# A change to a kernel

A Trainium2 kernel in raw Bass. Each change is traced through the code before it is run; then its result is given, and at the end why.

## The inputs

From the reference program:

~~~python
D_MODEL = 1024
BATCH = 1
SEQ = 1024
DEPTH = 1
MEM_LEN = 256
EXPAND = 2
D_MIX = EXPAND * D_MODEL
GLA_HEADS = 4
GLA_HEAD_K = 128
GLA_HEAD_V = 256
GLA_KEY_WIDTH = GLA_HEADS * GLA_HEAD_K
GLA_VAL_WIDTH = GLA_HEADS * GLA_HEAD_V
GLA_LOWRANK = 16
GLA_GATE_TAU = 16.0
HGRN_HEADS = 4
HGRN_HEAD_DIM = 128
HGRN_WIDTH = HGRN_HEADS * HGRN_HEAD_DIM
LB_FLOOR = 1e-30
XATTN_HEADS = 4
XATTN_HEAD_DIM = 128
XATTN_WIDTH = XATTN_HEADS * XATTN_HEAD_DIM
SPLIT_SIZES = (GLA_KEY_WIDTH, GLA_KEY_WIDTH, GLA_VAL_WIDTH, GLA_LOWRANK,
               HGRN_WIDTH, HGRN_WIDTH, HGRN_WIDTH,
               XATTN_WIDTH,
               D_MIX)
D_IN_PROJ = 6160
CHUNK = 16
NORM_EPS = 1e-6
PLE_DIM = 256
CHUNK_2 = 128
A_GROUPS = 8
A_GROUP_DIM = D_MODEL // A_GROUPS
A_WIDTH = A_GROUPS * A_GROUP_DIM
B_HEADS = 8
B_QK_DIM = 64
B_V_DIM = 2 * B_QK_DIM
B_QK_WIDTH = B_HEADS * 2 * B_QK_DIM
B_WIDTH = B_HEADS * B_V_DIM
Q_BLOCK = 128
ROPE_THETA = 10000.0
LN_EPS = 1e-5
RMS_EPS = 1e-5
def setup_inputs(seed=0):
    out = dict(first_inputs(seed))
    for name, value in second_inputs(seed + 1).items():
        if name != "x":
            out[name + "_2"] = value
    return out
def setup_inputs(seed=0):
    import zlib
    import numpy as np
    out = dict(_drawn_inputs(seed))
    spreads = {}
    factors = {'gla_b_gate': 3.449,
     'a_ln_g_2': 35.718,
     'a_ln_b_2': 64.0,
     'a_b_s_2': 8.0,
     'b_lam_q1_2': 3.693,
     'b_lam_k1_2': 8.0,
     'b_lam_q2_2': 64.0,
     'b_lam_k2_2': 64.0,
     'b_subln_g_2': 8.0}
    for name, (base, spread) in spreads.items():
        noise = np.random.default_rng([zlib.crc32(name.encode()), seed]).standard_normal(out[name].shape)
        drawn = base * np.exp(spread * noise) if base else spread * noise
        out[name] = __import__('jax').numpy.asarray(drawn.astype(out[name].dtype))
    for name, factor in factors.items():
        out[name] = (out[name] * factor).astype(out[name].dtype)
    return out
~~~

## The kernel

This version passes the check below. Parts that the changes do not touch are left out, as marked.

~~~python
from contextlib import ExitStack
import concourse.bass as bass
import concourse.mybir as mybir
import numpy as np
F32 = mybir.dt.float32
F32R = mybir.dt.float32r
I32 = mybir.dt.int32
ACT = mybir.ActivationFunctionType
ALU = mybir.AluOpType
AX = mybir.AxisListType
P = 128
TOK = 1024
# ... lines 13 to 15 left out
HALF = 512
# ... lines 17 to 27 left out
UNIT = 2 * P
UNITS = TOK // UNIT
FIRST = 4
BLK = P // 2
# ... lines 32 to 51 left out
def build(nc, I, out):
# ... lines 53 to 67 left out
    with ctx:
# ... lines 69 to 72 left out
        ident = sb("ident", [P, P])
# ... lines 74 to 78 left out
        norm_half = sb("norm_half", [P, 4])
# ... lines 80 to 109 left out
        with ExitStack() as own:
# ... lines 111 to 116 left out
            rZ = sb("rec_z", [P, UNITS, LEVELS + 2, UNIT], F32, own)
# ... lines 118 to 122 left out
            ron = sb("rec_on", [P, 2, 2 * P], F32, own)
            rjunk = sb("rec_junk", [P, 2 * P], F32, own)
            rmx = sb("rec_mx", [P, 2, HALF], F32, own)
# ... lines 126 to 191 left out
        def bank(n, count=1):
# ... lines 193 to 196 left out
        ps_6, ps_7 = bank(6)[:, 0, :], bank(7)[:, 0, :]
# ... lines 198 to 203 left out
        def give_credits(eng, engine):
            for s, credit in credits.get(engine, []):
                eng.sem_inc(s, credit)
# ... lines 207 to 225 left out
        def phase_end(eng, n):
            eng.drain().then_inc(phase, 1)
            eng.wait_ge(phase, 5 * n)
# ... lines 229 to 275 left out
        def load_pair(sp, pair):
            for b in range(2):
                row = pair * (2 * P) + b * P
                sp.wait_ge(w_split, pair * 2 + (b + 1))
                sp.dma_start(w_raw[:, b, :, :].rearrange("p k n -> p (k n)"),
                             I["weights"][bass.ds(row if isinstance(pair, int) else sp.snap(row), P), :]
# ... lines 282 to 286 left out
        def gemm_sp(sp, segs):
            with sp.Fori(segs[0].first // 2 + 1, min((segs[-1].first + segs[-1].n) // 2 + 1, TOTAL_BLOCKS // 2)) as pair:
                load_pair(sp, pair)
# ... lines 290 to 301 left out
        PARTS = 4
        def gemm_part(pe, s, it, b, i, part, filled=None):
# ... lines 304 to 366 left out
        class Beside:
# ... lines 368 to 371 left out
            def products(self, pe, it, slot, filled=None):
                for n in range(self.cuts[slot], self.cuts[slot + 1]):
                    pair, b, i, part = n // (8 * PARTS), n // (4 * PARTS) % 2, n // PARTS % 4, n % PARTS
                    gemm_part(pe, self.segs[pair], it, b, i, part, filled if n < 4 * PARTS else None)
# ... lines 376 to 448 left out
        def all_stored(eng, segs):
            for n in range(SLOTS):
                eng.wait_ge(stored[n], 16 * (segs[-1].u_end + 1))
        def all_products(eng, segs):
            eng.wait_ge(tile_done, 4 * (segs[-1].first + segs[-1].n) + 8)
        def first_products(eng, segs):
            eng.wait_ge(tile_done, 4 * (segs[-1].first + segs[-1].n) + 7)
# ... lines 456 to 462 left out
        def p0_sp(sp):
            sp.dma_start(mem_in[:], I["mem"].rearrange("(t p) d -> p t d", p=P)).then_inc(mem_ld, 16)
            for to, of in ((ident, "ident"), (cols, "cols"), (causal, "causal")):
# ... lines 466 to 520 left out
        def memory_out(dve, n):
            dve.wait_ge(mem_prod, n + 1)
            of = ps_6 if n % 2 == 0 else ps_7
# ... lines 524 to 546 left out
        def bounds_dve(dve):
            nc.vector.tensor_scalar(norm_half[:], cols[:, GLAN:GLAN + 4], 0.5, None, ALU.mult)
# ... lines 549 to 565 left out
        def memory_product(pe, n):
# ... lines 567 to 570 left out
            o = (ps_6 if n % 2 == 0 else ps_7)[:, 0:MEM]
# ... lines 572 to 577 left out
        def p0_pe(pe):
            pe.wait_ge(consts_in, 48)
            pe.wait_ge(scaled, MT)
            for k in range(KT):
                if k >= 4:
                    pe.wait_ge(mem_ev, k - 3)
                for t in range(MT):
                    last = nc.tensor.transpose(ps_fill[k % 4][:, t * P:(t + 1) * P],
                                               mem_in[:, t, k * P:(k + 1) * P], ident[:])
# ... lines 587 to 596 left out
        def fill_transposes(pe, x, n0, ready, before, halves_=range(2)):
            for n in range(halves_[0] * KT, (halves_[-1] + 1) * KT):
                fill_transpose(pe, x, n0, ready, before, n)
        def fill_transpose(pe, x, n0, ready, before, n):
# ... lines 601 to 605 left out
            for j in range(CH):
                last = nc.tensor.transpose(ps_fill[n % 4][:, j * P:(j + 1) * P],
                                           x[:, CH * h + j, k * P:(k + 1) * P], ident[:])
# ... lines 609 to 705 left out
        def gate_inputs(act, pair):
            for h in (2 * pair, 2 * pair + 1):
                act.wait_ge(z_prod, h + 1)
                if pair:
# ... lines 710 to 712 left out
        def gate_logs(act, pair, part):
            d = 4 * pair
            for h in range(2):
# ... lines 716 to 721 left out
                else:
                    act.wait_ge(g_dve, d + h + 3)
                    head = 2 * pair + h
# ... lines 725 to 790 left out
        r_in_b, r_in_qk, r_in_v = [[sem(f"{n}{h}") for h in range(2)] for n in ("r_in_b", "r_in_qk", "r_in_v")]
        r_b, r_D, r_E = (sem(n) for n in ("r_b", "r_D", "r_E"))
        r_Z, r_Zs, r_sc, r_kt = sem("r_Z"), sem("r_Zs"), sem("r_sc"), sem("r_kt")
        r_kTe = credited("r_kTe", "act", 1)
        r_kv = credited("r_kv", "pe", 1)
        r_S = credited("r_S", "dve", 7)
# ... lines 797 to 799 left out
        r_o = credited("r_o", "pe", 8)
# ... lines 801 to 803 left out
        r_mx = credited("r_mx", "dve", 1)
# ... lines 805 to 813 left out
        def every_head(eng, body):
            for head in range(2 * HEADS):
                body(eng, head, gla if head < HEADS else hgrn,
# ... lines 817 to 835 left out
        def load_qk(sp, row, mixer, h):
            for to, of in ((rq, mixer.q), (rk, mixer.k)):
                sp.dma_start(to[:, half(h)], of[bass.ds(row, P), half(h)]).then_inc(r_in_qk[h], 16)
# ... lines 839 to 864 left out
        def store_mixed(sp, head, mixer, h):
            rows = mixed(sp, head, mixer)
            sp.dma_start(mixT[:, half(h)][rows, :].rearrange("(v p) n -> p v n", p=P), rmx[:, 0:mixer.nv, :]).then_inc(r_st, 16)
# ... lines 868 to 881 left out
        def first_pool(pool):
            for u in range(2):
                operands(pool, 0, gla, u)
# ... lines 885 to 895 left out
        def head_sp(sp, head, mixer, after):
            block_of_head(sp, head, 0)
            if after:
                row = row_of(sp, head + 1)
                sp.wait_ge(r_E, head * 16 + 8)
# ... lines 901 to 903 left out
                load_qk(sp, row, after, 0)
                sp.wait_ge(r_E, head * 16 + 16)
                load_gates(sp, head + 1, 1)
                sp.wait_ge(r_o, head * 8 + (4 + 8))
                value_stored(sp, head + 1)
                load_values(sp, head + 1, after, 0)
            sp.wait_ge(r_mx, head * 8 + (4 + 1))
            store_mixed(sp, head, mixer, 0)
            block_of_head(sp, head, 1)
            if after:
                gate_stored(sp, head + 1)
                load_gate(sp, head + 1, after, 0)
                sp.wait_ge(r_o, head * 8 + (7 + 8))
                load_qk(sp, row, after, 1)
                sp.wait_ge(r_o, head * 8 + (8 + 8))
                load_values(sp, head + 1, after, 1)
            if not after:
                sp.wait_ge(r_st, 16 * (2 * HEADS + 1))
                fill_load(sp, mix_slots, mixT[0:D, :], FILLED0, range(3))
                sp.wait_ge(gate_silu, 2 * 2 * HEADS)
                fill_load(sp, mix_slots, mixT[0:D, :], FILLED0, range(3, 4))
                sp.wait_ge(r_o, head * 8 + (6 + 8))
                sp.dma_start(cmk[:].rearrange("p h m -> p (h m)"), mk_dram).then_inc(c_mem, 16)
                block_stored(sp, REC_BLOCKS - 3)
                cross_queries(sp, 0)
                sp.wait_ge(r_R, head * 8 + (8 + 1))
                sp.dma_start(X[:, :, 0:HALF], I["x"].rearrange("(t p) d -> p t d", p=P)[:, :, 0:HALF]).then_inc(x_in, 16)
                sp.wait_ge(r_o, head * 8 + (8 + 8))
                sp.dma_start(cmv[:].rearrange("p t n -> p (t n)"), mv_dram).then_inc(c_values, 16)
                block_stored(sp, REC_BLOCKS - 2)
                cross_gates(sp, 0)
                fill_load(sp, mix_slots, mixT[0:D, :], FILLED0, range(4, 7))
            sp.wait_ge(r_mx, head * 8 + (8 + 1))
            if after:
                load_gate(sp, head + 1, after, 1)
            store_mixed(sp, head, mixer, 1)
        def block_halves(ap, s):
            v = ap.rearrange("p (n a s) -> p n a s", a=2, s=s)
            return v[:, :, 0, :], v[:, :, 1, :]
        def unit_tokens(u):
            return slice(u * UNIT, (u + 1) * UNIT)
        def part_levels(part):
            return range(FIRST) if part == 0 else range(FIRST, LEVELS)
        def ahead(head, mixer, after, n):
            return (head, mixer, n // 2, n % 2) if n < 2 * UNITS else (head + 1, after, n // 2 - UNITS, n % 2)
        def exponents(dve, head, mixer, u, part):
            here = unit_tokens(u)
            if part == 0:
                dve.wait_ge(r_in_b[u // 2], head * 16 + 16)
                nc.vector.tensor_tensor_scan(rb[:, here], reset[:], rb[:, here], 0.0, ALU.mult, ALU.add).then_inc(r_b, 1)
                dve.wait_ge(r_b, head * 4 + (u + 1))
                dve.wait_ge(r_o, head * 8 + (2 * u + 2))
            for j in part_levels(part):
                s = P >> (j + 1)
                d1, d2 = block_halves(rZ[:, u, j, :], s)
                b1, b2 = block_halves(rb[:, here], s)
                mid = b1[:, :, s - 1:s].broadcast_to([P, UNIT // (2 * s), s])
                nc.vector.tensor_tensor(d1, mid, b1, ALU.subtract)
                last = nc.vector.tensor_tensor(d2, b2, mid, ALU.subtract)
            if part == 1:
                b3 = rb[:, here].rearrange("p (c n) -> p c n", n=P)
                last = nc.vector.tensor_tensor(rZ[:, u, KS, :].rearrange("p (c n) -> p c n", n=P),
                                               b3[:, :, P - 1:P].broadcast_to([P, 2, P]), b3, ALU.subtract)
            last.then_inc(r_D, 1)
            if part == 1:
                dve.wait_ge(r_in_qk[u // 2], head * 32 + 32)
                dve.wait_ge(r_E, head * 16 + (4 * u + 2))
                nc.vector.tensor_tensor(rZ[:, u, QS, :], rZ[:, u, QS, :], rq[:, here], ALU.mult).then_inc(r_Q, 1)
        def decays(act, head, mixer, u, part):
            here = unit_tokens(u)
            act.wait_ge(r_D, head * 8 + (2 * u + part + 1))
            z = rZ[:, u, 0:FIRST, :] if part == 0 else rZ[:, u, FIRST:KS + 1, :]
            nc.scalar.activation(z, z, ACT.Exp, scale=mixer.scale).then_inc(r_E, 1)
            if part == 0:
                nc.scalar.activation(rZ[:, u, QS, :], rb[:, here], ACT.Exp, scale=mixer.scale).then_inc(r_E, 1)
                ends = rb[:, here].rearrange("p (c n) -> p c n", n=P)[:, :, P - 1]
                act.wait_ge(r_S, head * 7 + min(2 * u + 2, 7))
                nc.scalar.activation(rdec[:, 2 * u:2 * u + 2], ends, ACT.Exp, scale=mixer.scale).then_inc(r_E, 1)
        def operands(pool, head, mixer, u):
            here = unit_tokens(u)
            pool.wait_ge(r_in_qk[u // 2], head * 32 + 32)
            pool.wait_ge(r_E, head * 16 + (4 * u + 1))
            level_operands(pool, u, here, 0).then_inc(r_Z, 1)
        def short_operands(dve, head, mixer, u):
            here = unit_tokens(u)
            dve.wait_ge(r_E, head * 16 + (4 * u + 4))
            level_operands(dve, u, here, 1)
            dve.tensor_tensor(rZ[:, u, KS, :], rZ[:, u, KS, :], rk[:, here], ALU.mult).then_inc(r_Zs, 1)
        def level_operands(eng, u, here, part):
            for j in part_levels(part):
                s = P >> (j + 1)
                z1, z2 = block_halves(rZ[:, u, j, :], s)
                k1, _ = block_halves(rk[:, here], s)
                _, q2 = block_halves(rq[:, here], s)
                eng.tensor_tensor(z1, z1, k1, ALU.mult)
                last = eng.tensor_tensor(z2, z2, q2, ALU.mult)
            return last
        def p2_pool(pool):
            every_head(pool, head_pool_rec)
        def head_pool_rec(pool, head, mixer, after):
            for c in range(NT):
                if c % 2 == 0 and (after or c + 4 < 2 * UNITS):
                    operands(pool, *ahead(head, mixer, after, c + 4)[:3])
                pool.wait_ge(r_ss, head * 8 + (c + 1))
                root(pool, small[:, 8 + c:9 + c], small[:, c:c + 1], E1, r_rs, head * 16 + (2 * c + 1))
        def low_after(dve, tile):
            if tile % 4 == 3:
                n = REC_AT + tile // 4 + 2
                split_low(dve, n // 2, n % 2)
        def p2_dve(dve):
            exponents(dve, 0, gla, 2, 0)
            dve.wait_ge(g_st, 16 * 2 * HEADS)
            every_head(dve, head_dve_rec)
        def head_dve_rec(dve, head, mixer, after):
            w = mixer.nv * P
            for c in range(NT):
                then = (head, c + 1) if c < NT - 1 else (head + 1, 0) if after else None
                if c % 2 == 0 and (after or c + 3 < 2 * UNITS):
                    short_operands(dve, *ahead(head, mixer, after, c + 3)[:3])
                if after or c + 5 < 2 * UNITS:
                    exponents(dve, *ahead(head, mixer, after, c + 5))
                if then:
                    rec_mask(dve, *then)
                if c % CH == 1:
                    gate_product(dve, head, mixer, c // CH)
                if c >= 2:
                    gated(dve, head, mixer, c - 2)
                if not then:
                    fill_low(dve, mix_slots, FILLED0, range(3))
                if then:
                    rec_sum(dve, *then)
                if c < NT - 1:
                    dve.wait_ge(r_kv, head * 7 + (c + 2))
                    dve.wait_ge(r_o, head * 8 + (c + 1 + 8))
                    if c == 0:
                        nc.vector.tensor_copy(rS[:, 0:w], ps_kv[:, 0:w]).then_inc(r_S, 1)
                    else:
                        nc.vector.scalar_tensor_tensor(rS[:, 0:w], rS[:, 0:w], rdec[:, c:c + 1], ps_kv[:, 0:w],
                                                       ALU.mult, ALU.add).then_inc(r_S, 1)
                if then:
                    rec_place(dve, *then)
                if head or c:
                    for n in rec_tiles_of(head - (c == 0), (c - 1) % NT):
                        low_after(dve, n)
                else:
                    split_low(dve, REC_AT // 2, 1)
            if not after:
                fill_low(dve, mix_slots, FILLED0, range(3, 4))
            gated(dve, head, mixer, NT - 2)
            gated(dve, head, mixer, NT - 1)
        def rec_mask(dve, head, c):
            dve.wait_ge(r_sc, head * 8 + (c + 1))
            dve.wait_ge(r_R, head * 8 + (c + 1))
            nc.vector.tensor_tensor(rM, ps_a[:, c % 2, :].rearrange("p (l n) -> p l n", n=BLK), lmask[:],
                                    ALU.mult).then_inc(r_M, 1)
        def rec_sum(dve, head, c):
            dve.wait_ge(r_M, head * 8 + (c + 3))
            nc.vector.tensor_reduce(rC[:], rM[:, 0:LEVELS].rearrange("p l n -> p n l"), AX.X, ALU.add).then_inc(r_C, 1)
        def rec_place(dve, head, c):
            dve.wait_ge(r_C, head * 8 + (c + 1))
            dve.wait_ge(r_o, head * 8 + (c - 1 + 8))
            nc.vector.tensor_scalar(rsc[:, c % 2, 0:BLK], rC[:], upper[:, 0:1], None, ALU.mult)
            nc.vector.scalar_tensor_tensor(rsc[:, c % 2, BLK:P], rC[:], upper[:, 1:2], rM[:, LEVELS, :], ALU.mult,
                                           ALU.add).then_inc(r_R, 1)
        def gated(dve, head, mixer, c):
            if c % CH == 0:
                dve.wait_ge(gate_silu, head * 2 + c // CH + 1)
                dve.wait_ge(r_st, head * 32 + 16 * (c // CH + 1))
            dve.wait_ge(r_F, head * 8 + (c + 1 + 2))
            tok = slice(c % CH * P, (c % CH + 1) * P)
            for v in range(mixer.nv):
                n = v if mixer is gla else HGN - GLAN
                last = nc.vector.scalar_tensor_tensor(rmx[:, v, tok], ps_7[:, v * P:(v + 1) * P], norm_half[:, n:n + 1],
                                                      rgt[:, c // CH, v, tok], ALU.mult, ALU.mult)
            last.then_inc(r_mx, 1)
        def gate_tanh(act, head, mixer, h):
            act.wait_ge(r_in_g[h], head * 16 + 16)
            if head or h:
                act.wait_ge(gate_silu, head * 2 + h)
            nc.scalar.activation(rth[:, 0:mixer.nv, :], rgt[:, h, 0:mixer.nv, :], ACT.Tanh, scale=0.5).then_inc(gate_th, 1)
        def gate_product(dve, head, mixer, h):
            g = rgt[:, h, 0:mixer.nv, :]
            dve.wait_ge(gate_th, head * 2 + h + 1)
            nc.vector.scalar_tensor_tensor(g, rth[:, 0:mixer.nv, :], 1.0, g, ALU.add, ALU.mult).then_inc(gate_silu, 1)
        def p2_act(act):
            every_head(act, head_act_rec)
        def head_act_rec(act, head, mixer, after):
            w = mixer.nv * P
            for c in range(NT):
                if c + 1 < NT - 1:
                    rec_keys(act, head, c + 1)
                    if head == 0 and c == 0:
                        decays(act, 0, gla, 2, 0)
                elif c == NT - 1 and after:
                    rec_keys(act, head + 1, 0)
                if c:
                    normed(act, head, mixer, c - 1)
                act.wait_ge(r_o, head * 8 + (c + 1 + 8))
                nc.scalar.activation(rjunk[:, 0:w], r_banks[c % 2][:, 0:w], ACT.Square, scale=w ** -0.5,
                                     accum_out=small[:, c:c + 1]).then_inc(r_ss, 1)
                if after or c + 5 < 2 * UNITS:
                    decays(act, *ahead(head, mixer, after, c + 5))
                if c % CH == 0:
                    gate_tanh(act, head, mixer, c // CH)
                if c < NT - 1:
                    beside_results(act, head, c)
                if not after and c == NT - 2:
                    act.wait_ge(tile_done, 4 * (gemm_rec[-1].first + 2) + 7)
                    fill_high(act, mix_slots, 0, range(3))
            if not after:
                fill_high(act, mix_slots, 0, range(3, 4))
            normed(act, head, mixer, NT - 1)
            if after:
                beside_results(act, head, NT - 1)
            else:
                evacuate(act, *rec_tile(REC_BLOCKS * 4 - 1))
        def beside_results(act, head, c):
            for n in rec_tiles_of(head, c):
                evacuate(act, *rec_tile(n))
                if n % 4 == 3:
                    split_high(act, *rec_block(n // 4))
        def normed(act, head, mixer, c):
            w = mixer.nv * P
            act.wait_ge(r_rs, head * 16 + (2 * c + 2))
            act.wait_ge(r_F, head * 8 + (c + 1))
            nc.scalar.activation(ron[:, c % 2, 0:w], r_banks[c % 2][:, 0:w], ACT.Copy,
                                 scale=small[:, 8 + c:9 + c]).then_inc(r_on, 1)
        def rec_keys(act, head, c):
            act.wait_ge(r_kt, head * 7 + (c + 1))
            act.wait_ge(r_kv, head * 7 + (max(c - 1, 0) + 1))
            nc.scalar.activation(rkT[:, c % 2, :], ps_keys, ACT.Copy).then_inc(r_kTe, 1)
        def p2_pe(pe):
            rec_products(pe, 0, 0)
            every_head(pe, head_pe_rec)
        def head_pe_rec(pe, head, mixer, after):
            w = mixer.nv * P
            for c in range(NT):
                u, tok = c // 2, slice(c % 2 * P, (c % 2 + 1) * P)
                if c < NT - 1:
                    rec_products(pe, head, c + 1)
                elif after:
                    rec_products(pe, head + 1, 0)
                beside_chunk(pe, head, c, range(REC_PARTS - 1))
                if c < NT - 1:
                    if c % CH == 0:
                        pe.wait_ge(r_in_v[c // CH], head * 16 + 16)
                    pe.wait_ge(r_kTe, head * 7 + min(c + 3, NT))
                    pe.wait_ge(r_S, head * 7 + (c + 7))
                    nc.tensor.matmul(ps_kv[:, 0:w], rkT[:, c % 2, :], rv[:, c, 0:w], start=True, stop=True).then_inc(r_kv, 1)
                pe.wait_ge(r_on, head * 8 + (c + 1))
                o = r_banks[c % 2][:, 0:w]
                if c:
                    pe.wait_ge(r_S, head * 7 + (c + 7))
                    pe.wait_ge(r_Q, head * 4 + (u + 1))
                    nc.tensor.matmul(o, rZ[:, u, QS, tok], rS[:, 0:w], start=True, stop=False)
                pe.wait_ge(r_R, head * 8 + (c + 2))
                nc.tensor.matmul(o, rsc[:, c % 2, :], rv[:, c, 0:w], start=(c == 0), stop=True).then_inc(r_o, 1)
                beside_chunk(pe, head, c, range(REC_PARTS - 1, REC_PARTS))
                if c:
                    rec_turn(pe, head, mixer, c - 1)
            if not after:
                cross_scores(pe, 0, 0, 0)
            rec_turn(pe, head, mixer, NT - 1)
        def rec_turn(pe, head, mixer, c):
            pe.wait_ge(r_on, head * 8 + (c + 3))
            pe.wait_ge(r_mx, head * 8 + (c + 1))
            for v in range(mixer.nv):
                last = nc.tensor.transpose(ps_7[:, v * P:(v + 1) * P], ron[:, c % 2, v * P:(v + 1) * P], ident[:])
            last.then_inc(r_F, 1)
        def rec_products(pe, head, c):
            u, tok = c // 2, slice(c % 2 * P, (c % 2 + 1) * P)
            if c % 2 == 0:
                pe.wait_ge(r_Z, head * 4 + (u + 1))
                pe.wait_ge(r_Zs, head * 4 + (u + 1))
            pe.wait_ge(r_M, head * 8 + (c + 1))
            to = ps_a[:, c % 2, :].rearrange("p (l n) -> p l n", n=BLK)
            z = rZ[:, u, 0, tok]
            nc.tensor.matmul(to[:, LEVELS, :], z, z[:, BLK:P], start=True, stop=True)
            for j in range(1, LEVELS):
                for b in range(2):
                    rows = slice(b * BLK, (b + 1) * BLK)
                    z = rZ[:, u, j, tok][:, rows]
                    nc.tensor.matmul(to[rows, j - 1, :], z, z, start=True, stop=True)
            for b in range(2):
                rows = slice(b * BLK, (b + 1) * BLK)
                here = slice(c * P + b * BLK, c * P + (b + 1) * BLK)
                last = nc.tensor.matmul(to[rows, LEVELS - 1, :], rk[:, here], rq[:, here], start=True, stop=True)
            last.then_inc(r_sc, 1)
            if c < NT - 1:
                pe.wait_ge(r_kTe, head * 7 + (c + 1))
                pe.wait_ge(r_S, head * 7 + (max(c, 1) + 6))
                nc.tensor.transpose(ps_keys, rZ[:, u, KS, tok], ident[:]).then_inc(r_kt, 1)
        c_in, c_mem = [sem("c_in0"), sem("c_in1")], sem("c_mem")
        c_in_g, GATES_IN_BEFORE = r_in_g, 16 * 2 * HEADS
        c_values, VALUES_BEFORE = r_in_v[0], 16 * 2 * HEADS
        c_nm, c_r, c_t, c_te, c_o, c_ss, c_f, c_F = (
            sem(n) for n in ("c_nm", "c_r", "c_t", "c_te", "c_o", "c_ss", "c_f", "c_F"))
        c_s, c_rs = sem("c_s"), sem("c_rs")
        c_e = credited("c_e", "act", 4)
        c_on = credited("c_on", "dve", 1)
        c_mx = credited("c_mx", "dve", 4)
        c_st = [credited(f"c_st{j}", "act", 16) for j in range(2)]
        x_in, bc_in, x2_st = sem("x_in"), sem("bc_in"), sem("x2_st")
        C_AT = GATE + 3 * 512
        XSCALE = P ** -0.5
        PAIRS = HEADS // 2
        def halves():
            return [(j, hf, 2 * j + hf) for j in range(2) for hf in range(2)]
        def p3_sp(sp):
            fill_load(sp, mix_slots, mixT[0:D, :], FILLED0, range(7, LOADS))
            cross_queries(sp, 1)
            cross_gates(sp, 1)
            beside_cross.weights(sp, 0)
            all_stored(sp, gemm_rec)
            for head in (2, 3):
                sp.wait_ge(c_mx, 2 * head + 2)
                cross_queries(sp, head)
                cross_gates(sp, head)
                if head == 2:
                    sp.dma_start(X[:, :, HALF:], I["x"].rearrange("(t p) d -> p t d", p=P)[:, :, HALF:]).then_inc(x_in, 16)
            beside_cross.weights(sp, 1)
            for j in range(2):
                sp.wait_ge(c_st[j], 16 * 2)
            for n in (0, 1, 2, 4, 5, 6):
                rest_load(sp, n)
        def cross_queries(sp, head):
            sp.dma_start(cq[:, head % 2, :], feat1[XQ + head * P:XQ + (head + 1) * P, :]).then_inc(c_in[head % 2], 16)
        def cross_gates(sp, head):
            sp.dma_start(cg[:, head % 2, :], feat1[C_AT + head * P:C_AT + (head + 1) * P, :]).then_inc(c_in_g[head % 2], 16)
        REST_SLOTS = {0: 0, 1: 1, 2: 2, 4: 3, 5: 0, 6: 1}
        def rest_load(sp, n):
            slot, h, rows = REST_SLOTS[n], n // 4, D + n % 4 * (2 * P)
            if n > 4:
                sp.wait_ge(fill_lo, FILLED1 + 2 * slot + 2)
            sp.dma_start(rest_slots[slot], mixT[rows:rows + 2 * P, half(h)].rearrange("(a p) n -> p a n", p=P)
                         ).then_inc(part_in[slot], 16)
        def rest_slice(n, a):
            return cmx[:, a, half(n // 4)] if n % 4 == 3 else rest_slots[REST_SLOTS[n]][:, a, :]
        def rest_high(act, loads):
            for n in loads:
                if n % 4 == 3:
                    act.wait_ge(c_mx, 4 + 2 * PAIRS + 3 + n // 4)
                else:
                    act.wait_ge(part_in[REST_SLOTS[n]], 16 * (5 if n > 4 else 4))
                for a in range(2):
                    nc.scalar.activation(at_hi[:, n % 4 * 2 + a, half(n // 4)], rest_slice(n, a), ACT.Copy).then_inc(fill_hi, 1)
        def rest_low(dve, loads):
            for n in loads:
                for a in range(2):
                    k, here = n % 4 * 2 + a, half(n // 4)
                    dve.wait_ge(fill_hi, FILLED1 + 2 * n + a + 1)
                    nc.vector.tensor_tensor(at_lo[:, k, here], rest_slice(n, a), at_hi[:, k, here].bitcast(F32),
                                            ALU.subtract).then_inc(fill_lo, 1)
        def cross_scores(pe, it, j, hf):
            n = 2 * j + hf
            if n == 0 and it == 0:
                pe.wait_ge(c_mem, 16)
            if hf == 0:
                pe.wait_ge(c_in[j], it * 16 + 16)
            pe.wait_ge(c_e, it * 16 + (4 * n + 4))
            for b in range(CH):
                t = CH * hf + b
                last = nc.tensor.matmul(ps_a[:, b // 2, (b % 2) * MEM:(b % 2 + 1) * MEM], cq[:, j, t * P:(t + 1) * P],
                                        cmk[:, it * 2 + j, :], start=True, stop=True)
            last.then_inc(c_s, 1)
        def p3_pe(pe):
            for it in range(PAIRS):
                for j, hf, n in halves():
                    beside_cross.products(pe, it, 4 * n, lambda k, h: FILLED0 + h * KT + k)
                    if n or it:
                        cross_scores(pe, it, j, hf)
                    beside_cross.products(pe, it, 4 * n + 1, lambda k, h: FILLED0 + h * KT + k)
                    pe.wait_ge(c_e, it * 16 + (4 * n + 8))
                    pe.wait_ge(c_on, it * 4 + (n + 1))
                    for b in range(CH):
                        for m in range(MT):
                            i = MT * b + m
                            last = nc.tensor.transpose(ps_b[:, i // 4, (i % 4) * P:(i % 4 + 1) * P],
                                                       cp[:, b, m * P:(m + 1) * P], ident[:])
# ... lines 1283 to 1296 left out
                    for b in range(CH):
                        last = nc.tensor.transpose(ps_7[:, b * P:(b + 1) * P], con[:, b, :], ident[:])
# ... lines 1299 to 1352 left out
        def p3_dve(dve):
            for it in range(PAIRS):
                for j, hf, n in halves():
# ... lines 1356 to 1395 left out
                    tok = slice(hf * HALF, (hf + 1) * HALF)
                    nc.vector.scalar_tensor_tensor(cmx[:, j, tok], ps_7, norm_half[:, 3:4], cg[:, j, tok], ALU.mult,
# ... lines 1398 to 1412 left out
        def fill_low(dve, slots, before, loads):
            for n in loads:
                for a in range(2):
                    k, here = n % 4 * 2 + a, half(n // 4)
                    dve.wait_ge(fill_hi, before + 2 * n + a + 1)
                    nc.vector.tensor_tensor(at_lo[:, k, here], slots[n % 4][:, a, :], at_hi[:, k, here].bitcast(F32),
# ... lines 1419 to 1551 left out
        def block_products_done(eng, m):
            if m < Q_N - 1:
                eng.wait_ge(q_done, PRODUCTS * (m + 1))
            else:
                eng.wait_ge(tile_done, ALL_QUARTERS + 8)
        def block_sums_done(eng, m):
            if m < Q_N - 1:
                eng.wait_ge(q_dve, 5 * m + 7)
            else:
                eng.wait_ge(tile_out, ALL_QUARTERS + 2)
# ... lines 1562 to 1590 left out
        def corner_free(eng, m, corner):
            eng.wait_ge(stored[corner], (Q_BLOCKS[m][0].u0 + 2 * Q_BLOCKS[m][1] + Q_BLOCKS[m][2] + 1) * 16)
# ... lines 1593 to 1778 left out
        def row_of(eng, n):
            return n * P if isinstance(n, int) else eng.snap(n * P)
# ... lines 1781 to 1793 left out
        def rope(eng, x, swapped, ready, done, head):
            for third in range(3):
                rope_third(eng, x, swapped, ready, done, head, third)
# ... lines 1797 to 1805 left out
        def rope_third(eng, x, swapped, ready, done, head, third):
            to = x
            if third == 0:
                eng.wait_ge(ready, 160 * (head + 1))
                eng.tensor_tensor(to[:], to[:], dcos[:], ALU.mult).then_inc(done, 1)
            elif third == 1:
                eng.tensor_tensor(swapped[:], swapped[:], dsin[:], ALU.mult).then_inc(done, 1)
            else:
                eng.wait_ge(done, 3 * head + 2)
                eng.tensor_tensor(to[:], to[:], swapped[:], ALU.add).then_inc(done, 1)
# ... lines 1816 to 1915 left out
        def outputs_norm(dve, it, qb):
            dve.wait_ge(d_rs, it * 16 + (2 * qb + 2))
            dve.wait_ge(d_F, it * 8 + (qb + 1))
            nc.vector.tensor_scalar(don[:, qb % 2, :], ps_7[:, 0:P], small[:, 13:14], None, ALU.mult).then_inc(d_on, 1)
        def outputs_gate(dve, it, qb):
            dve.wait_ge(d_F, it * 8 + (qb + 3))
            tok = slice(qb * P, (qb + 1) * P)
            nc.vector.scalar_tensor_tensor(dy[:, tok], ps_6[:, 0:P], dlam[:, 6:7], dg[it % 2][:, tok], ALU.mult,
# ... lines 1924 to 1972 left out
        def values_load(eng, head):
            row = head * P
            eng.dma_start(dv[head % 2][:], tok2[:, VH + row:VH + row + P].rearrange("(t p) n -> p t n", p=P)).then_inc(d_in_v, 16)
            eng.dma_start(dg[head % 2][:], feat2[ZB + row:ZB + row + P, :]).then_inc(d_in_g, 16)
        def head_act(act, it):
# ... lines 1978 to 1980 left out
            for qb in range(NT):
# ... lines 1982 to 2006 left out
                nc.scalar.activation(djunk[:], ps_7[:, 0:P], ACT.Square, scale=P ** -0.5,
# ... lines 2008 to 2033 left out
        def head_pe(pe, it):
# ... lines 2035 to 2037 left out
            for qb in range(NT):
# ... lines 2039 to 2043 left out
                for j in range((qb + 4) // 4):
# ... lines 2045 to 2048 left out
                    for b in range(w):
                        kb = 4 * j + b
                        last = nc.tensor.transpose(ps_6[:, b * P:(b + 1) * P], da[:, kb * P:(kb + 1) * P], ident[:])
# ... lines 2052 to 2060 left out
                for kb in range(qb + 1):
                    last = nc.tensor.matmul(ps_7[:, 0:P], daT[:, kb, :], dv[it % 2][:, kb, :], start=(kb == 0), stop=(kb == qb))
# ... lines 2063 to 2067 left out
        def outputs_transpose(pe, it, qb):
            pe.wait_ge(d_on, it * 8 + (qb + 2))
            pe.wait_ge(d_y, it * 8 + (qb + 1))
            nc.tensor.transpose(ps_6[:, 0:P], don[:, qb % 2, :], ident[:]).then_inc(d_F, 1)
# ... lines 2072 to 2101 left out
        def mixing_u(sp, it, p):
            here = slice(it * (4 * P) + p * (2 * P), it * (4 * P) + (p + 1) * (2 * P))
            sp.dma_start(branch[:, :, here], feat2[UA:UA + D, here].rearrange("(g p) n -> p g n", p=P)).then_inc(s_in_u[p], 16)
# ... lines 2105 to 2150 left out
        def mixing_gelu(act, it, p):
            pair = branch[:, :, it * (4 * P) + p * (2 * P):it * (4 * P) + (p + 1) * (2 * P)]
            act.wait_ge(s_in_u[p], it * 16 + 16)
            nc.scalar.activation(pair, pair, ACT.Gelu).then_inc(s_f, 1)
# ... lines 2155 to 2244 left out
        def branch_gate(dve, it, p):
            pair = branch[:, :, bass.ds(it * (4 * P) + p * (2 * P), 2 * P)]
            dve.wait_ge(s_f, it * 8 + GATES[it][p])
            nc.vector.tensor_tensor(pair, pair, sz[:], ALU.mult).then_inc(s_vn, 1)
# ... lines 2249 to 2289 left out
        def p9_sp(sp):
            for it in range(2):
                for n in range(8):
                    row, tok = it * (4 * P) + n // 2 * P, half(n % 2)
                    sp.wait_ge(m_out, it * 8 + (n + 1))
                    for to, of in ((mga, feat2[GA:GA + D, tok]), (mgb, feat2[GB:GB + D, tok]), (mpb, prodB[:, tok])):
# ... lines 2296 to 2331 left out
        def last_tile(pe, n):
# ... lines 2333 to 2336 left out
            for j in range(2):
                tok = slice((2 * i + j) * P, (2 * i + j + 1) * P)
                o = ps_gemm[n % 2][:, j * CB:(j + 1) * CB]
                for k in range(KT):
                    wh, wl, ah, al = w_hi[b][:, k, :], w_lo[b][:, k, :], at_hi[:, k, tok], at_lo[:, k, tok]
# ... lines 2342 to 2555 left out
def kernel(**inputs):
# ... lines 2557 to 2574 left out
    arrays = {
# ... lines 2576 to 2590 left out
        "ident": np.eye(P, dtype=np.float32),
# ... lines 2592 to 2599 left out
    feed, I = {}, {}
# ... lines 2601 to 2603 left out
        I[name] = nc.dram_tensor(f"in_{name}", v.shape, mybir.dt.from_np(v.dtype), kind="ExternalInput").ap()
# ... lines 2605 to 2608 left out
~~~

## The check

Each version is built for the chip and then run in the instruction-level simulator with its race detector on. The run must end, and the outputs must be finite and agree with the reference within bounds. A version can fail by a data race, a semaphore race, a deadlock, NaN or inf, wrong values, a read of memory that it has not written, or a refusal by the build. The simulator fills memory that was never written with NaN and refuses most reads of bytes that still belong to an earlier tile.

## Change 1, to the kernel above

~~~diff
--- before.py
+++ after.py
@@ -1073,7 +1073,7 @@
             tok = slice(c % CH * P, (c % CH + 1) * P)
             for v in range(mixer.nv):
                 n = v if mixer is gla else HGN - GLAN
-                last = nc.vector.scalar_tensor_tensor(rmx[:, v, tok], ps_7[:, v * P:(v + 1) * P], norm_half[:, n:n + 1],
+                last = nc.vector.scalar_tensor_tensor(rmx[:, v, tok], turned(c, v), norm_half[:, n:n + 1],
                                                       rgt[:, c // CH, v, tok], ALU.mult, ALU.mult)
             last.then_inc(r_mx, 1)
         def gate_tanh(act, head, mixer, h):
@@ -1164,11 +1164,14 @@
             if not after:
                 cross_scores(pe, 0, 0, 0)
             rec_turn(pe, head, mixer, NT - 1)
+        def turned(c, v):
+            return ps_7[:, (c % 2 * 2 + v) * P:(c % 2 * 2 + v + 1) * P]
         def rec_turn(pe, head, mixer, c):
             pe.wait_ge(r_on, head * 8 + (c + 3))
-            pe.wait_ge(r_mx, head * 8 + (c + 1))
+            if head or c:
+                pe.wait_ge(r_mx, head * 8 + c)
             for v in range(mixer.nv):
-                last = nc.tensor.transpose(ps_7[:, v * P:(v + 1) * P], ron[:, c % 2, v * P:(v + 1) * P], ident[:])
+                last = nc.tensor.transpose(turned(c, v), ron[:, c % 2, v * P:(v + 1) * P], ident[:])
             last.then_inc(r_F, 1)
         def rec_products(pe, head, c):
             u, tok = c // 2, slice(c % 2 * P, (c % 2 + 1) * P)
@@ -1191,7 +1194,6 @@
             last.then_inc(r_sc, 1)
             if c < NT - 1:
                 pe.wait_ge(r_kTe, head * 7 + (c + 1))
-                pe.wait_ge(r_S, head * 7 + (max(c, 1) + 6))
                 nc.tensor.transpose(ps_keys, rZ[:, u, KS, tok], ident[:]).then_inc(r_kt, 1)
         c_in, c_mem = [sem("c_in0"), sem("c_in1")], sem("c_mem")
         c_in_g, GATES_IN_BEFORE = r_in_g, 16 * 2 * HEADS
~~~

### Trace

1. Hunks in order.
 - `gated`: the DVE source changes from `ps_7[:, v*P:(v+1)*P]` to `turned(c, v)`.
 - `turned` is new: columns `(c%2*2+v)*P` of `ps_7`. `rec_turn` writes there. Its wait goes from `r_mx >= head*8+c+1` to `r_mx >= head*8+c`, and is skipped for head 0, c 0.
 - `rec_products`: the wait `r_S >= head*7+(max(c,1)+6)` before the transpose into `ps_keys` is removed.

2. Shapes. `ps_7` is `bank(7)[:, 0, :]`, one bank of 512 fp32. With c even, v=0,1 give columns 0..255; with c odd, 256..511. The last access ends at 512, inside the bank. HGRN's `norm_half` index is unchanged. Operands stay a PSUM source, a scalar pointer and SBUF on DVE, and a transpose to PSUM on PE. `turned` is defined before any head function runs, so the name resolves.

3. Do the same columns get overwritten too early? `r_mx` has credit 1, and gated chunk n brings it to head*8+n+2. Turn c now waits for head*8+c, which means gated c-2 is done. For c=3, head 0: `r_mx >= 3`, credit plus gated 0 and 1. Turn 3 writes 256..511, last read by gated 1. For head 1, c=0: `>= 8`, so gated 6 is done, whose columns 0..255 are reused. Byte for byte the double buffer is sound.

4. Is gated c-1 ordered before turn c in another way? Both use bank 7 over all partitions. Middle trip, head 0, c=3. PE iteration 4 issues `rec_products(5)`, the kv product, the `o` products, then turn 3. DVE iteration 4 does `rec_mask(5)`, then gated 2, then `rec_sum`, the state update 4 and `rec_place(5)`.
 PE waits in iteration 4: `r_S >= 11`, meaning updates 0..3, the last made in DVE iteration 3; `r_R >= 6`, meaning place 4, also iteration 3; `r_on` for turn 3, `>= 6`. None names anything after gated 2.

5. Could `r_on` carry it? `normed(3)` on ACT waits for `r_rs` from Pool, and `r_F >= 4`. `gated` shows that turn c done is c+1+2, so 4 means turn 1. No edge from gated 2. The Pool root follows `r_ss`, an ACT increment. `beside_chunk` is left out, but the DVE split it could consume from iteration 4, `low_after`, comes at that iteration's end, and nothing printed makes it a condition.
 In the other direction, gated 2 waits only for `r_F >= 5`, which is turn 2. So gated 2 can read columns 0..255 of bank 7 while turn 3 writes 256..511.

6. Does disjointness of columns rescue it? The Trainium skill's PSUM page says two engines on one bank and quadrant collide even at disjoint columns, and that guarding goes by bank and quadrant. The old wait `head*8+c+1` demanded gated c-1, exactly this order. The new value removes it. This is an unordered PE write against a DVE read in one bank.

7. Removed `r_S` wait. `r_S` has credit 7, with 7 updates a head. For c=3, head 0, it asked for 9: updates 0 and 1, so the DVE had finished reading `ps_kv` from product 1. What remains before the `ps_keys` transpose is `r_kTe >= 4`: keys 2 copied by ACT, which says nothing about DVE. `r_M >= 4` gives mask 1, which DVE does in iteration 0, before update 1. For even c, `r_Zs` comes from `short_operands` in iteration c-2, ahead of update c-2. So update 1 can still be reading `ps_kv` when PE transposes keys 3.

8. Does that matter? Only if `ps_keys` and `ps_kv` share a bank; their definitions are left out. A hint is the kv product's `r_kTe >= head*7+min(c+3, NT)`: it waits for the copy of keys c+1, one more than `rkT[:, c%2]` needs, which fits one shared bank. The byte ranges are taken to be separate in either case. Probable second collision, not settled by the printed lines.

9. Semaphore and deadlock check. Both edits only weaken waits, with no new increments, so no cycle is added. The wait skipped at head 0, c 0 needed 1, which the credit met; earlier users of bank 7 (`memory_out`) are not ordered by a credit. Last turn, c=7: `r_mx >= head*8+7`, gated 5 done; gated 6 may be in flight. The same pattern as step 4, and `cross_scores` adds only its own waits.

10. Weighing. Values would be right by bytes. The certain lack of an edge is turn c against gated c-1 in bank 7, from c=1 of head 0 onward; the `ps_keys`/`ps_kv` pair is likely the same kind of fault and may be met earlier. Both are PSUM bank conflicts without order. With the race detector on, the forecast is a data race.

Verdict before the run: it fails with a data race (chance of passing: 5 in 100).

### Result

The version failed with a data race.

~~~text
PsumBankConflict: PSUM bank conflict (core 0): DVE READ(bank4) and the earlier PE WRITE(bank4) both use PSUM bank 4, partitions 0-31, and nothing orders them: the earlier instruction is PE instruction #1788 and engine DVE is only synchronized with PE instructions through #1766.
Prior Instruction I-12678 :  PE Matmult wait:S[r_kTe]>=3 out=[dt.float32@bank4_set:[[1024, 128], [1, 128]]] in=[dt.float32@ident_set:[[128, 128], [1, 128]], dt.float32@rec_z_set+4096:[[9216, 128], [1, 128]]] start_tensor_calc=True stop_tensor_calc=True is_transpose=True tile_size=(128, 128) tile_position=(0, 0)  update:S[r_kt]++1
Current Instruction I-6268 : DVE TensorCopy wait:S[r_o]>=9 out=[dt.float32@rec_state_set:[[256, 128], [1, 256]]] in=[dt.float32@bank4_set+256:[[1024, 128], [1, 256]]]  update:S[r_S]++1
~~~

## Why change 1 failed

Another version passed the same check. Against the failing version (the hunks that bear on the fault; 3 others are left out):

~~~diff
--- before.py
+++ after.py
@@ -1073,7 +1084,7 @@
             tok = slice(c % CH * P, (c % CH + 1) * P)
             for v in range(mixer.nv):
                 n = v if mixer is gla else HGN - GLAN
-                last = nc.vector.scalar_tensor_tensor(rmx[:, v, tok], turned(c, v), norm_half[:, n:n + 1],
+                last = nc.vector.scalar_tensor_tensor(rmx[:, v, tok], ps_7[:, v * P:(v + 1) * P], norm_half[:, n:n + 1],
                                                       rgt[:, c // CH, v, tok], ALU.mult, ALU.mult)
             last.then_inc(r_mx, 1)
         def gate_tanh(act, head, mixer, h):
@@ -1164,14 +1175,11 @@
             if not after:
                 cross_scores(pe, 0, 0, 0)
             rec_turn(pe, head, mixer, NT - 1)
-        def turned(c, v):
-            return ps_7[:, (c % 2 * 2 + v) * P:(c % 2 * 2 + v + 1) * P]
         def rec_turn(pe, head, mixer, c):
             pe.wait_ge(r_on, head * 8 + (c + 3))
-            if head or c:
-                pe.wait_ge(r_mx, head * 8 + c)
+            pe.wait_ge(r_mx, head * 8 + (c + 1))
             for v in range(mixer.nv):
-                last = nc.tensor.transpose(turned(c, v), ron[:, c % 2, v * P:(v + 1) * P], ident[:])
+                last = nc.tensor.transpose(ps_7[:, v * P:(v + 1) * P], ron[:, c % 2, v * P:(v + 1) * P], ident[:])
             last.then_inc(r_F, 1)
         def rec_products(pe, head, c):
             u, tok = c // 2, slice(c % 2 * P, (c % 2 + 1) * P)
@@ -1194,6 +1202,7 @@
             last.then_inc(r_sc, 1)
             if c < NT - 1:
                 pe.wait_ge(r_kTe, head * 7 + (c + 1))
+                pe.wait_ge(r_S, head * 7 + (max(c, 1) + 6))
                 nc.tensor.transpose(ps_keys, rZ[:, u, KS, tok], ident[:]).then_inc(r_kt, 1)
         c_in, c_mem = [sem("c_in0"), sem("c_in1")], sem("c_mem")
         c_in_g, GATES_IN_BEFORE = r_in_g, 16 * 2 * HEADS
~~~

The message pairs two accesses to bank 4. The PE instruction writes `ps_keys`. Its wait `r_kTe`>=3 and its source offset 4096 = 2304 + 7*256 make it the transpose of head 0, chunk 2. The DVE TensorCopy waits `r_o`>=9 and reads the bank from element 256. It is update 0, the copy of `ps_kv` at c=0.

PE issues product kv 0 and output 0, then `rec_products(pe, 0, 2)`. DVE needs only `r_kv`>=2 and `r_o`>=9, both met before that transpose. The transpose needs keys 1 copied (`r_kTe`>=3), and `r_M`>=3 means mask 0, which DVE does ahead of update 0. `r_Zs` for that unit also precedes update 0. So neither side waits for the other. The removed wait asked for max(2,1)+6 = 8. With credit 7, that is update 0 finished.

The repair restores `pe.wait_ge(r_S, head * 7 + (max(c, 1) + 6))`, a cure. The columns, 0..127 and 256..511, are disjoint, but the deciding rule, from the Trainium skill's page on PSUM and from the message, goes by bank and quadrant. That page reports an error and mostly wrong data for colliding reads on trn2, so on a chip the state copy could read wrong values if the two overlap in time (not run).

The trace in hindsight. The forecast was right. Step 7 decided it: it found that the removed `r_S` wait leaves the `ps_kv` read unordered with the next keys transpose. It traced chunk 3 against update 1, while the message names chunk 2 against update 0. Step 8 guessed the shared bank because the definitions are left out; the message settles it as bank 4. Step 10 put the bank 7 pair first and this one second, though it allowed that this one might come earlier. The bank 7 pair of steps 4 to 6 follows from the printed waits but was not reported. The passing version does not have it, since `r_mx` again asks for head*8+c+1.

To carry over. When a wait between PE and DVE is removed or lowered, find every pair of their accesses to one PSUM bank and quadrant that it ordered, disjoint columns included, and look for another edge for each.
